# A change to a kernel

A Trainium2 kernel in raw Bass. Each change is traced through the code before it is run; then its result is given, and at the end why.

## The inputs

From the reference program:

~~~python
D_MODEL = 1024
BATCH = 1
SEQ = 256
DEPTH = 2
HEAD_DIM = 64
MOBA_HEADS = D_MODEL // (2 * HEAD_DIM)
NSA_HEADS = D_MODEL // (2 * HEAD_DIM)
NSA_KV_GROUPS = 2
NSA_HPG = NSA_HEADS // NSA_KV_GROUPS
MOBA_BLOCK = 256
MOBA_TOPK = 3
CMP_LEN = 32
CMP_STRIDE = 16
SLC_BLOCK = 64
SLC_TOPN = 16
WINDOW = 512
Q_CHUNK = 128
RMS_EPS = 1e-6
NEG = -1e9
FORCE_BONUS = 1e4
MOBA_W = MOBA_HEADS * HEAD_DIM
NSA_W = NSA_HEADS * HEAD_DIM
KV_W = NSA_KV_GROUPS * HEAD_DIM
SPLITS = [MOBA_W] * 4 + [NSA_W] + [KV_W] * 6 + [3 * NSA_HEADS] + [NSA_W]
D_IN = sum(SPLITS)
GRID_W = 64
NA_HEADS = 16
NA_HEAD_DIM = D_MODEL // NA_HEADS
NA_WIN_H = 8
NA_WIN_W = 16
MLA_HEADS = 16
MLA_Q_LORA = D_MODEL // 4
MLA_KV_LORA = D_MODEL // 8
MLA_NOPE = 64
MLA_ROPE = 32
MLA_V = 64
ROPE_THETA = 10000.0
Q_BLOCK = 128
FFN_DIM = 2816
N_EXPERTS = 8
TOP_K = 2
EXPERT_DIM = 1792
NORM_EPS = 1e-6
_drawn_inputs = setup_inputs
def setup_inputs(seed=0):
    out = dict(first_inputs(seed))
    for name, value in second_inputs(seed + 1).items():
        if name != "x":
            out[name + "_2"] = value
    return out
def setup_inputs(seed=0):
    import zlib
    import numpy as np
    out = dict(_drawn_inputs(seed))
    spreads = {}
    factors = {'pe_k': 8.0,
     'na_rpb_2': 8.0,
     'mla_q_norm_2': 8.0,
     'mla_kv_norm_2': 8.0,
     'final_norm_2': 5.639}
    for name, (base, spread) in spreads.items():
        noise = np.random.default_rng([zlib.crc32(name.encode()), seed]).standard_normal(out[name].shape)
        drawn = base * np.exp(spread * noise) if base else spread * noise
        out[name] = __import__('jax').numpy.asarray(drawn.astype(out[name].dtype))
    for name, factor in factors.items():
        out[name] = (out[name] * factor).astype(out[name].dtype)
    return out
~~~

## The kernel

This version passes the check below. Parts that the changes do not touch are left out, as marked.

~~~python
from contextlib import ExitStack
import numpy as np
import concourse.bass as bass
from concourse import mybir
F32 = mybir.dt.float32
F32R = mybir.dt.float32r
ALU = mybir.AluOpType
ACT = mybir.ActivationFunctionType
AX_X = mybir.AxisListType.X
P = 128
D = 1024
S = 256
MT = S // P
KT = D // P
HD = 64
# ... lines 16 to 115 left out
def ring_plan(size, lengths, released):
# ... lines 117 to 119 left out
    for p in PHASES:
# ... lines 121 to 123 left out
        for _ in range(reps):
# ... lines 125 to 318 left out
def build(nc, dram):
    ctx = ExitStack()
    with ctx:
# ... lines 322 to 338 left out
        par = sb("par", [P, dram["par"].shape[1]])
# ... lines 340 to 387 left out
        xn_l = nc.alloc_sbuf_tensor_at("xn_l", [P, MT, D], F32, offset=y_at)
# ... lines 389 to 400 left out
        xn_n = nc.alloc_sbuf_tensor_at("xn_n", [P, MT, D], F32, offset=nakz_at + 4 * 2 * S * 4)
        take, pos = region(arena)
        xn_f = take("xn_f", [P, MT, D])
# ... lines 404 to 416 left out
        row_no, before, token = rc[:, 0:S], rc[:, S:S + P], rc[:, S + P:S + P + MT]
# ... lines 418 to 441 left out
        PS = ctx.enter_context(nc.psum_tensor("PS", [P, 8, 512], F32))
# ... lines 443 to 447 left out
        def pcol(name, a=0, b=None):
            s0, n = pc[name]
            return par[:, s0 + a:s0 + (n if b is None else b)]
# ... lines 451 to 458 left out
        ident = pcol("ident")
# ... lines 460 to 480 left out
        def mla_pairs():
            out = []
            for half in range(2):
                for m in range(MT):
                    for j in range(4):
                        p = 4 * half + j
                        out.append(dict(
                            half=half, m=m, pair=p, group=2 * half + m, first=j == 0,
# ... lines 489 to 493 left out
        def na_pairs():
            out = []
            for half in range(2):
                for m in range(MT):
                    for j in range(4):
                        p = 4 * half + j
                        first = 2 * 64 if m == 0 else 0
                        out.append(dict(
                            half=half, m=m, pair=p, group=2 * half + m, first=j == 0,
                            q=naq[:, p, m * P:(m + 1) * P], k=nakz[:, p, :, :],
                            v=[[nav[:, t, h * HD:(h + 1) * HD] for t in range(MT)] for h in (2 * p, 2 * p + 1)],
                            bias=[rp[:, j, a, first:first + S] for a in range(2)]))
            return out
        NAPAIRS = na_pairs()
        def lay_pairs():
            out = []
            for gi, (b, m) in enumerate([(b, m) for b in ("sel", "win", "moba") for m in range(2)]):
                nk = (m + 1) * P
                tok = slice(m * P, (m + 1) * P)
                for j in range(4):
                    u = dict(group=gi, branch=b, m=m, first=j == 0, nk=nk)
# ... lines 515 to 542 left out
        def _(sp):
            e = Count(sg)
            def stream(phase, rep, base, stride):
                for i in range(len(STEPS[phase])):
# ... lines 547 to 549 left out
                    src = rep * stride + base + i if not isinstance(rep, int) else base + i
                    sp.dma_start(raw[:, r, :], dram["ws"][src]).then_inc(*e.inc(f"raw_in{r}", 16))
# ... lines 552 to 556 left out
            first = None
            for p in PHASES[:PHASES.index("more")]:
                if p == "pre":
                    e.enter(p)
                    sp.dma_start(par[:], dram["par"]).then_inc(*e.inc("par_in", 16))
                if p == "moe0":
                    first = base
# ... lines 564 to 569 left out
            with sp.Fori(0, MORE) as rep:
                e.enter("more", rep)
                with sp.If(count > rep):
                    which = sp.value_load(over[0:1, bass.ds(rep + 1, 1)], min_val=0, max_val=NEXP - 1)
                    stream("more", which, first, len(STEPS["more"]))
            e.enter("end")
            for i, (m, cols) in enumerate(((0, slice(0, D)), (1, slice(0, 512)), (1, slice(512, D)))):
                sp.wait_ge(*e.at("final", i + 1))
                sp.dma_start(dram["out"][:, m, cols], xn_f[:, m, cols]).then_inc(*e.inc("stored", 16))
            sp.wait_ge(*e.at("stored", 3, 16))
        @block.gpsimd
        def _(pool):
# ... lines 582 to 613 left out
            for name, n in (("x", MT), ("y", 1), ("split_used", SPL)):
                for _ in range(n):
# ... lines 616 to 657 left out
            for c in range(1, ROUNDS):
                positions, rnd = (rank[:, :, c], 0) if c < NEXP else (rank_more[:, c - NEXP, :], 1)
                for m in range(MT):
                    ins = g.tensor_scalar(sel[:, c, m, :], row_no[:, rnd * P:(rnd + 1) * P],
                                          positions[:, m:m + 1], None, ALU.is_equal)
            ins.then_inc(*e.inc("sel"))
            for j, p in enumerate(EXPERTS):
                e.enter(p)
                pool.wait_ge(*e.at("x_turned", 0))
                pool.wait_ge(sg.sem("token_of"), 2)
                g.indirect_dma_start(xt[:], None, x_rows,
                                     bass.IndirectOffsetOnAxis(ap=token_of[:, j + 1:j + 2], axis=0)
                                     ).then_inc(*e.inc("x_in_rows", 16))
            count = overfull(pool)
            for j in range(MORE):
                e.enter("more", j)
                with pool.If(count > j):
                    pool.wait_ge(*e.at("x_turned", 0))
                    g.indirect_dma_start(xt[:], None, x_rows,
                                         bass.IndirectOffsetOnAxis(ap=token_of[:, NEXP + j + 1:NEXP + j + 2], axis=0)
                                         ).then_inc(*e.inc("x_in_rows", 16))
                    pool.wait_ge(*e.at("saved", 1, 16))
            e.enter("end")
            pool.wait_ge(*e.at("row_of", 1))
            pool.wait_ge(*e.at("saved_last", 1, 16))
            every_row = y_rows.rearrange("r p d -> (r p) d")
            for m in range(MT):
                for i, dst in enumerate((ya, yb)):
                    k = MT * i + m
                    g.indirect_dma_start(dst[:, m, :], None, every_row,
                                         bass.IndirectOffsetOnAxis(ap=row_of[:, k:k + 1], axis=0)
                                         ).then_inc(*e.inc(f"y_row{k}", 16))
            rstd(1, [(0, 1, D)])
            rstd_halves(1, 6, "sq", "rstd", "mean_sq")
        @block.tensor
        def _(pe):
            t = nc.tensor
            e = Count(sg)
            def mm3(out, lhs, rhs, start, stop):
                t.matmul(out, lhs[0], rhs[0], start=start, stop=False, skip_group_check=True)
                t.matmul(out, lhs[0], rhs[1], start=False, stop=False, skip_group_check=True)
                return t.matmul(out, lhs[1], rhs[0], start=False, stop=stop, skip_group_check=True)
# ... lines 700 to 705 stand in the diff
                    pe.wait_ge(*e.at(f"bank{b}", used.get(b, 0)))
                used[b] = used.get(b, 0) + 1
            def tok_pieces(n, banks, width, first=True, fresh=False):
                for kh in range(2):
                    w = arrived(n + kh)
                    for ks in ((0, 1), (2, 3)) if fresh else ((0, 1, 2, 3),):
                        if fresh:
                            pe.wait_ge(*e.at("h", 2 * kh + ks[-1] // 2 + 1))
                        for m in range(MT):
                            if kh == 0 and ks[0] == 0 and first:
                                bank_free(banks[m])
                            for k in ks:
                                kt = kh * 4 + k
                                lhs = [a[:, kt, m * P:(m + 1) * P] for a in (hh, hl)]
                                rhs = [a[:, k * width:(k + 1) * width] for a in w]
                                last = mm3(PS[:, banks[m], 0:width], lhs, rhs, kt == 0, kt == KT - 1)
                                if m == MT - 1 and k == 3:
                                    last.then_inc(*e.inc("split_used"))
                                if k % 2 == 1:
                                    yield
            def feat_pieces(n, banks, order=(0, 1, 2, 3), fresh=False):
                for kh in range(2):
                    w = arrived(n + kh)
                    for ks in ((0, 1), (2, 3)) if fresh else ((0, 1, 2, 3),):
                        if fresh:
                            pe.wait_ge(*e.at("h", 2 * kh + ks[-1] // 2 + 1))
                        for i, f in enumerate(order):
                            b = banks[i // 2]
                            if kh == 0 and ks[0] == 0 and i % 2 == 0:
                                bank_free(b)
                            for k in ks:
                                kt = kh * 4 + k
                                lhs = [a[:, k * 512 + f * P:k * 512 + (f + 1) * P] for a in w]
                                last = mm3(PS[:, b, (i % 2) * S:(i % 2 + 1) * S], lhs, (hh[:, kt, :], hl[:, kt, :]),
                                           kt == 0 and i % 2 == 0, kt == KT - 1)
                            if i == 3 and ks[-1] == 3:
                                last.then_inc(*e.inc("split_used"))
                            yield
            def tok_slot(n, banks, width, first=True, fresh=False):
                for _ in tok_pieces(n, banks, width, first, fresh):
                    pass
            def feat_slot(n, banks, order=(0, 1, 2, 3), fresh=False):
                for _ in feat_pieces(n, banks, order, fresh):
                    pass
            def ada(j):
                pe.wait_ge(*e.at("raw_used", [i for i, s in enumerate(STEPS[e.phase]) if s == ("ada", j, 1)][0] + 1))
                bank_free(3)
                a = acc[:, j % 2, :]
                if j % 6 < 4:
                    for c in range(4):
                        last = t.matmul(PS[:, 3, c:c + 1], a[:, c * P:(c + 1) * P], ones[:, 0:1],
                                        start=True, stop=True)
                else:
                    if j % 6 == 4:
                        pe.wait_ge(*e.at("brow", 0 if e.phase == "mla" else j // 6 + (e.phase != "lay0"), 16))
                    t.matmul(PS[:, 3, :], ones[:], a, start=True, stop=False)
# ... lines 762 to 777 stand in the diff
                        part(b, 0)
                    part(b, 1).then_inc(*e.inc("turned"))
            def layer(l):
                e.resume("lay0") if l == 0 else e.enter("lay1")
                used.clear()
                LP = LPS[l]
                unit = 6 if l == 0 else 0
                def cmp1():
                    pe.wait_ge(*e.at("kk", 1))
                    pe.wait_ge(*e.at("ck_in", 1, 16))
                    out = PS[:, 3, 0:6 * T_CMP].rearrange("p (g t) -> p g t", g=6)
                    for i in range(16):
                        last = t.matmul(out, ckb[:, i * P:(i + 1) * P],
                                        kk[:, 0:6, i:i + 8 * (T_CMP - 1) + 1:8], start=i == 0, stop=i == 15)
                    last.then_inc(*e.inc("cmp1"))
                def cmp2():
                    pe.wait_ge(*e.at("cmp_act", 1))
                    pe.sem_inc(settled)
                    for g in range(2):
                        t.matmul(PS[g * HD:(g + 1) * HD, 3, 0:T_CMP], LP["ck2"][0:HD, :],
                                 cw[0:HD, 64 + g * 15:64 + g * 15 + 15], start=True, stop=True)
                    for g in range(2):
                        last = t.matmul(PS[0:T_CMP, 3, 64 + g * HD:64 + (g + 1) * HD],
                                        cw[HD:P, 64 + g * 15:64 + g * 15 + 15], LP["cv2"][HD:P, :],
                                        start=True, stop=True)
                    last.then_inc(*e.inc("cmp2"))
                def cmp_scores():
                    pe.wait_ge(*e.at("cmp_kv", 3))
                    for g in range(2):
                        t.matmul(PS[:, 3, g * HD:(g + 1) * HD], rep_sel[0:T_CMP, g, :],
                                 cw[0:T_CMP, 160 + g * HD:160 + (g + 1) * HD], start=True, stop=True)
                    for m in range(MT):
                        c = P + 2 * m * 64
                        out = PS[:, 3, c:c + P].rearrange("p (g x) -> p g x", g=2)
                        for j in range(4):
                            last = t.matmul(out[:, :, j * 16:j * 16 + T_CMP], qn[:, j, m * P:(m + 1) * P],
                                            cw[:, 128:128 + 2 * T_CMP].rearrange("p (g x) -> p g x", g=2),
                                            start=True, stop=True)
                    last.then_inc(*e.inc("cscores"))
                def cmp_turn():
                    pe.wait_ge(*e.at("cprobs", 2))
                    for m in range(MT):
                        last = t.transpose(PS[:, 3, m * P:(m + 1) * P], ce[:, m, :], ident)
# ... lines 821 to 834 left out
                def turn_probs(i):
# ... lines 836 to 839 left out
                    for c in range(2 * u["nk"] // P):
                        last = t.transpose(PS[:, PS_PT, c * P:(c + 1) * P], lgp[:, i % 3, c * P:(c + 1) * P], ident)
                    last.then_inc(*e.inc("probs_t"))
                def values(i):
                    u = PAIRS[i]
                    pe.wait_ge(*e.at("pt", i + 1))
                    if u["first"] and u["group"] >= 1:
# ... lines 847 to 849 left out
                        for c in range(n):
                            last = t.matmul(PS[:, PS_O, h * HD:(h + 1) * HD],
                                            ptp[:, i % 2, (a * n + c) * P:(a * n + c + 1) * P], u["v"][a][c],
                                            start=c == 0, stop=c == n - 1)
                    last.then_inc(*e.inc("pv"))
                def turn_y(half, m, bank):
                    for q in range(4):
                        kt = 4 * half + q
                        last = t.transpose(PS[:, bank, q * P:(q + 1) * P], y[:, m, kt * P:(kt + 1) * P], ident)
                    last.then_inc(*e.inc("turned"))
                def projections():
                    for s in range(3, 8):
                        b = LAY_BANK[2 * s:2 * s + 2]
                        yield from feat_pieces(2 * s, b) if s in LAY_FEAT else tok_pieces(2 * s, b, 512)
                def out_nsa():
                    for m in range(MT):
                        pe.wait_ge(*e.at("h", 5 + m))
                        for c in range(2):
                            w = arrived(16 + c)
                            b = PS_OUT[m] + c
                            if b not in (1, 3):
                                bank_free(b)
                            for k in range(4):
                                lhs = [a[:, 4 + k, m * P:(m + 1) * P] for a in (hh, hl)]
                                last = mm3(PS[:, b, :], lhs, [a[:, k * 512:(k + 1) * 512] for a in w], k == 0, False)
                                if m == 1 and k == 3:
                                    last.then_inc(*e.inc("split_used"))
                                if k % 2 == 1:
                                    yield
                def out_moba(m):
                    pe.wait_ge(*e.at("h", 7 + m))
                    for c in range(2):
                        if m == 0 and c == 1:
                            pe.wait_ge(*e.at("y", 4))
                            turn_y(0, 1, 5)
                        w = arrived(18 + c)
                        for k in range(4):
                            lhs = [a[:, k, m * P:(m + 1) * P] for a in (hh, hl)]
                            last = mm3(PS[:, PS_OUT[m] + c, :], lhs, [a[:, k * 512:(k + 1) * 512] for a in w],
                                       False, k == 3)
                        if m == 1:
                            last.then_inc(*e.inc("split_used"))
# ... lines 892 to 898 stand in the diff
                    ada(4)
                tok_slot(4, LAY_BANK[4:6], 280)
                if l == 0:
                    ada(5)
                pe.wait_ge(*e.at("lc_in", 0, 16))
                for b in LAY_BANK[1:6]:
                    pe.wait_ge(*e.at(f"bank{b}", 1))
                scores(0)
                fill, out = projections(), out_nsa()
                for i in range(LAY_TICKS):
                    if i == 15:
                        pe.wait_ge(*e.at(f"bank{LAY_BANK[10]}", lay_uses(10)))
                        pe.wait_ge(*e.at(f"bank{LAY_BANK[11]}", lay_uses(11)))
                    if i == 17:
                        pe.wait_ge(*e.at(f"bank{LAY_BANK[12]}", lay_uses(12)))
                        pe.wait_ge(*e.at(f"bank{LAY_BANK[13]}", lay_uses(13)))
                    if i + 1 < LAY_PAIRS:
                        scores(i + 1)
                    if i == 0:
                        if l == 0:
                            pe.wait_ge(*e.at("bank3", 2))
                        cmp1()
                    if i in (2, 5):
                        pe.wait_ge(*e.at("bank3", used[3]))
                    if i == 2:
                        cmp2()
                    if i == 3:
                        cmp_scores()
                    if i == 5:
                        cmp_turn()
                    if i == 9:
                        pe.wait_ge(*e.at("cout_used", 2))
                    if i == 1:
                        pe.wait_ge(*e.at("cmp_u", 1))
                    if i in LAY_ADA and i != 4:
                        ada(unit + LAY_ADA[i])
                    if i == 22:
                        pe.wait_ge(*e.at("y", 3))
                        pe.wait_ge(*e.at("logits", 2 * 23))
                        turn_y(0, 0, 4)
                    if i >= 3 and PAIRS[i - 2]["first"]:
                        values(i - 2)
                    for _ in range(LAY_FILL[i][0]):
                        next(fill)
                    for _ in range(LAY_OUT.get(i, 0) // 2):
# ... lines 944 to 951 left out
                    for _ in range(LAY_FILL[i][1]):
                        next(fill)
                    for _ in range(LAY_OUT.get(i, 0) // 2):
                        next(out)
                    if i == 1 or i >= 1 and not PAIRS[i - 1]["first"]:
# ... lines 957 to 990 left out
            def turn_tokens(k):
                pe.wait_ge(*e.at("x_in_rows", k, 16))
                for kt in range(KT):
                    last = t.transpose(PS[:, 6 + kt // 4, (kt % 4) * P:(kt % 4 + 1) * P],
                                       xt[:, kt * P:(kt + 1) * P], ident)
                last.then_inc(*e.inc("x_turned"))
            def expert(first=False):
# ... lines 998 to 1006 left out
                        last.then_inc(*e.inc("split_used"))
                def turn_act(s):
                    pe.wait_ge(*e.at("act_tok", s + 1))
                    if s >= 1:
                        pe.wait_ge(*e.at("act_lo", s))
                    for f in range(2):
                        last = t.transpose(PS[:, 2, f * P:(f + 1) * P], hb[:, s % 2, f * P:(f + 1) * P], ident)
                    last.then_inc(*e.inc("act_turned"))
                def down(s):
                    w = arrived(moe_down(s))
                    pe.wait_ge(*e.at("act_lo", s + 1))
                    if s == 0:
                        pe.wait_ge(*e.at("y_sb", 1))
                    for k in range(2):
                        for c in range(2):
                            last = mm3(PS[:, 4 + c, :], (eh[:, s % 4, k, :], el[:, s % 4, k, :]),
                                       [a[:, k * D + c * 512:k * D + (c + 1) * 512] for a in w],
                                       s == 0 and k == 0, s == MOE_SLOTS - 1 and k == 1)
                    last.then_inc(*e.inc("split_used"))
                up(0)
                up(1)
                turn_act(0)
                for s in range(2, MOE_SLOTS):
                    up(s)
                    if s == (4 if first else 3):
                        turn_tokens(1)
                    turn_act(s - 1)
                    if first and s == 2:
                        e.resume("go")
                        pe.wait_ge(*e.at("sel", 2))
                        tokens_of(3, range(1, ROUNDS))
                        e.resume("moe0")
                    if s >= MOE_LAG:
                        down(s - MOE_LAG)
                down(MOE_SLOTS - 3)
                turn_act(MOE_SLOTS - 1)
                down(MOE_SLOTS - 2)
                down(MOE_SLOTS - 1)
            def tokens_of(bank, cols):
                for c in cols:
                    for m in range(MT):
                        last = t.matmul(PS[:, bank, 32 + c:33 + c], sel[:, c, m, :], token[:, m:m + 1],
                                        start=m == 0, stop=m == MT - 1)
# ... lines 1050 to 1055 stand in the diff
                t.matmul(PS[:, 3, 0:8], before, ch[0], start=True, stop=True)
                t.matmul(PS[:, 3, 8:16], ones[:], ch[0], start=True, stop=False)
                t.matmul(PS[:, 3, 8:16], before, ch[1], start=False, stop=True).then_inc(*e.inc("ranked"))
                t.matmul(PS[:, 2, 0:8], ones[:], ch[0], start=True, stop=False)
# ... lines 1060 to 1066 stand in the diff
                    e.enter(p)
                    expert()
                count = overfull(pe)
                with pe.Fori(0, MORE) as rep:
                    e.enter("more", rep)
                    with pe.If(count > rep):
                        expert()
                e.enter("end")
                t.matmul(PS[:, 3, 0:1], ident, ones[:, 0:1], start=True, stop=True).then_inc(*e.inc("downs_done"))
            e.enter("pre")
            pe.wait_ge(*e.at("par_in", 1, 16))
            pe.wait_ge(*e.at("consts", 2))
            for j in range(2):
                ada(j)
            e.enter("lay0")
            turn(xn_l)
            e.resume("pre")
            for j in range(2, 4):
                ada(j)
            for l in range(2):
                layer(l)
            def neighbourhood():
                e.enter("na")
                used.clear()
                def scores(i):
                    u = NAPAIRS[i]
                    if i >= 2:
                        pe.wait_ge(*e.at("logits", 2 * (i - 1)))
                    t.matmul(PS[:, PS_S[i % 2], :].rearrange("p (a k) -> p a k", a=2), u["q"], u["k"],
                             start=True, stop=True).then_inc(*e.inc("scores"))
                def turn_probs(i):
                    pe.wait_ge(*e.at("probs", 2 * (i + 1)))
                    if i >= 1:
                        pe.wait_ge(*e.at("pt", i))
                    for c in range(4):
                        last = t.transpose(PS[:, PS_PT, c * P:(c + 1) * P], lgp[:, i % 3, c * P:(c + 1) * P], ident)
                    last.then_inc(*e.inc("probs_t"))
                def values(i):
                    u = NAPAIRS[i]
                    pe.wait_ge(*e.at("pt", i + 1))
                    if u["first"] and u["group"] >= 1:
                        pe.wait_ge(*e.at("o_used", u["group"]))
                    for a in range(2):
                        h = 2 * (u["pair"] % 4) + a
                        for c in range(2):
                            last = t.matmul(PS[:, PS_O, h * HD:(h + 1) * HD],
                                            ptn[:, i % 2, (2 * a + c) * P:(2 * a + c + 1) * P], u["v"][a][c],
                                            start=c == 0, stop=c == 1)
                    last.then_inc(*e.inc("pv"))
                def turn_o(g, bank):
                    pe.wait_ge(*e.at("o_used", g + 1))
                    for q in range(4):
                        last = t.transpose(PS[:, bank, q * P:(q + 1) * P], nao[:, g % 2, q * P:(q + 1) * P], ident)
                    last.then_inc(*e.inc("turned"))
                def projections():
                    for s in range(3, 6):
                        b = LAY_BANK[2 * s:2 * s + 2]
                        yield from feat_pieces(2 * s, b) if s < 5 else tok_pieces(2 * s, b, 512)
                def out_piece(half, m, c):
                    w = arrived(12 + 2 * half + c)
                    if half == 0:
                        bank_free(2 * m + c)
                    for k in range(4):
                        kt = 4 * half + k
                        lhs = [a[:, kt, m * P:(m + 1) * P] for a in (hh, hl)]
                        last = mm3(PS[:, 2 * m + c, :], lhs, [a[:, k * 512:(k + 1) * 512] for a in w],
                                   kt == 0, kt == KT - 1)
                        if k == 3 and m == 1:
                            last.then_inc(*e.inc("split_used"))
                        if k == 3 and half == 1 and m == 0 and c == 1:
                            last.then_inc(*e.inc("out_m0"))
                        if k % 2 == 1:
                            yield
                def out_sums():
                    pe.wait_ge(*e.at("h", 5))
                    for c in range(2):
                        yield from out_piece(0, 0, c)
                    pe.wait_ge(*e.at("h", 6))
                    yield from out_piece(0, 1, 0)
                    pe.wait_ge(*e.at("h", 7))
                    for c in range(2):
                        yield from out_piece(1, 0, c)
                    yield from out_piece(0, 1, 1)
# ... lines 1150 to 1160 stand in the diff
                for b in LAY_BANK[1:6]:
                    pe.wait_ge(*e.at(f"bank{b}", 1))
                scores(0)
                for i in range(NA_TICKS):
                    if i == 7:
                        for q in (6, 7, 8, 9):
                            pe.wait_ge(*e.at(f"bank{LAY_BANK[q]}", lay_uses(q)))
                    if i == 10:
                        for q in (10, 11):
                            pe.wait_ge(*e.at(f"bank{LAY_BANK[q]}", lay_uses(q)))
                    if i + 1 < NA_PAIRS:
                        scores(i + 1)
                    if i == 8:
                        pe.wait_ge(*e.at("bank3", 4))
                        turn_o(0, 3)
                    if i == 10:
                        pe.wait_ge(*e.at("h", 5))
                    if i == 13:
                        pe.wait_ge(*e.at("h", 6))
                    if i in NA_ADA:
                        ada(NA_ADA[i])
                    if i == 11:
                        pe.wait_ge(*e.at("bank3", 5))
                        turn_o(1, 3)
                    if i == 14:
                        pe.wait_ge(*e.at("bank3", 6))
                        turn_o(2, 3)
                    if i >= 3 and NAPAIRS[i - 2]["first"]:
                        values(i - 2)
                    for _ in range(NA_FILL[i][0]):
                        next(fill)
                    for _ in range(NA_OUT.get(i, 0) // 2):
                        next(out)
                    if i < NA_PAIRS:
                        turn_probs(i)
                    for _ in range(NA_FILL[i][1]):
                        next(fill)
                    for _ in range(NA_OUT.get(i, 0) - NA_OUT.get(i, 0) // 2):
                        next(out)
                    if i == 1 or i >= 1 and not NAPAIRS[i - 1]["first"]:
                        values(i - 1)
                next(out)
                turn_o(3, 5)
                for _ in out:
                    pass
# ... lines 1206 to 1212 stand in the diff
                    kt = 4 * half + k
                    last = t.transpose(PS[:, bank, k * P:(k + 1) * P], x[:, m, kt * P:(kt + 1) * P], ident)
                last.then_inc(*e.inc("x_t"))
            def route(m, half):
                pe.wait_ge(*e.at("x_t_sb", half + 1))
                for k in range(4):
                    kt = 4 * half + k
                    last = t.matmul(PS[:, m, 0:NEXP], x_t[m][:, kt, :], rwa[:, kt * NEXP:(kt + 1) * NEXP],
                                    start=kt == 0, stop=kt == KT - 1)
                if half == 1:
                    last.then_inc(*e.inc("router"))
            def latent():
                e.enter("mla")
                used.clear()
                def down():
                    for kh in range(2):
                        w = arrived(kh)
                        for ks in ((0, 1), (2, 3)) if kh == 0 else ((0, 1, 2, 3),):
                            pe.wait_ge(*e.at("h", 2 * kh + ks[-1] // 2 + 1))
                            for m in range(MT):
                                for k in ks:
                                    kt = kh * 4 + k
                                    lhs = [a[:, kt, m * P:(m + 1) * P] for a in (hh, hl)]
                                    last = mm3(PS[:, m, 0:416], lhs, [a[:, k * 416:(k + 1) * 416] for a in w],
                                               kt == 0, kt == KT - 1)
                                if kh == 1 and m == 0:
                                    last.then_inc(*e.inc("down_m0"))
                        last.then_inc(*e.inc("split_used"))
                def q_sums(n):
                    w = arrived(n)
                    for j in range(4):
                        bank_free(j)
                        for a in range(2):
                            f = 2 * j + a
                            for k in range(2):
                                lhs = [x_[:, k * D + f * P:k * D + (f + 1) * P] for x_ in w]
                                last = mm3(PS[:, j, a * S:(a + 1) * S], lhs, (hh[:, k, :], hl[:, k, :]),
                                           k == 0 and a == 0, k == 1)
                        last.then_inc(*e.inc("q_sum" if j < 3 else "split_used"))
                        yield
                def k_sums(half, banks):
                    w = arrived(3)
# ... lines 1255 to 1277 left out
                def turn_probs(i):
# ... lines 1279 to 1281 left out
                    for c in range(4):
                        last = t.transpose(PS[:, PS_PT, c * P:(c + 1) * P], lgp[:, i % 3, c * P:(c + 1) * P], ident)
                    last.then_inc(*e.inc("probs_t"))
                def values(i):
                    u = MLAPAIRS[i]
                    pe.wait_ge(*e.at("pt", i + 1))
                    if u["first"] and u["group"] >= 1:
                        pe.wait_ge(*e.at("o_used", u["group"]))
                    for a in range(2):
                        h = 2 * (u["pair"] % 4) + a
                        for c in range(2):
                            last = t.matmul(PS[:, PS_O, h * HD:(h + 1) * HD],
                                            ptm[:, i % 2, (2 * a + c) * P:(2 * a + c + 1) * P], u["v"][a][c],
                                            start=c == 0, stop=c == 1)
                    last.then_inc(*e.inc("pv"))
                def turn_o(g, bank):
                    pe.wait_ge(*e.at("o_used", g + 1))
                    for q in range(4):
                        last = t.transpose(PS[:, bank, q * P:(q + 1) * P], mo[:, g % 2, q * P:(q + 1) * P], ident)
                    last.then_inc(*e.inc("turned"))
                def out_piece(half, m, c):
                    w = arrived(5 + 2 * half + c)
                    if half == 0:
                        bank_free(2 * m + c)
                    for k in range(4):
                        kt = 4 * half + k
                        lhs = [a[:, kt, m * P:(m + 1) * P] for a in (hh, hl)]
                        last = mm3(PS[:, 2 * m + c, :], lhs, [a[:, k * 512:(k + 1) * 512] for a in w],
                                   kt == 0, kt == KT - 1)
                        if k == 3 and m == 1:
                            last.then_inc(*e.inc("split_used"))
                        if k == 3 and half == 1 and m == 0 and c == 1:
                            last.then_inc(*e.inc("out_m0"))
                        if k % 2 == 1:
                            yield
                def fill():
                    v_sums(1, (2, 3))
                    yield
                    yield from q_sums(4)
                def out():
                    pe.wait_ge(*e.at("h", 5))
                    for c in range(2):
                        yield from out_piece(0, 0, c)
                    pe.wait_ge(*e.at("h", 6))
                    yield from out_piece(0, 1, 0)
                    pe.wait_ge(*e.at("h", 7))
                    for c in range(2):
                        yield from out_piece(1, 0, c)
                    yield from out_piece(0, 1, 1)
# ... lines 1331 to 1343 stand in the diff
                k_sums(0, (4, 5))
                v_sums(0, (6, 7))
                k_sums(1, (0, 1))
                for b in range(2, 8):
                    pe.wait_ge(*e.at(f"bank{b}", 1))
                pe.wait_ge(*e.at("kr_set", 2))
                scores(0)
                fills, outs = fill(), out()
                for i in range(MLA_TICKS):
                    if i == 7:
                        for b in range(4):
                            pe.wait_ge(*e.at(f"bank{b}", used[b]))
                    if i + 1 < NA_PAIRS:
                        scores(i + 1)
                    if i == 7:
                        turn_o(0, 0)
                    if i == 11:
                        turn_o(1, 2)
                    if i == 14:
                        pe.wait_ge(*e.at("bank3", used[3]))
                        turn_o(2, 3)
                    if i >= 3 and MLAPAIRS[i - 2]["first"]:
                        values(i - 2)
                    if i in MLA_FILL:
                        next(fills)
                    for _ in range(MLA_OUT.get(i, 0) // 2):
                        next(outs)
                    if i < NA_PAIRS:
                        turn_probs(i)
                    if i in MLA_ADA:
                        ada(MLA_ADA[i])
                    for _ in range(MLA_OUT.get(i, 0) - MLA_OUT.get(i, 0) // 2):
                        next(outs)
                    if i == 1 or i >= 1 and not MLAPAIRS[i - 1]["first"]:
                        values(i - 1)
                next(outs)
                turn_o(3, 5)
                for _ in range(3):
                    next(outs)
                pe.wait_ge(*e.at("x", 1))
                for half in range(2):
                    turn_x(0, half, 4 + half)
                pe.wait_ge(*e.at("rwb", 1))
                t.matmul(PS[:, 0, 16:24], ones[:], rsum[:, 0:NEXP], start=True, stop=True)
                for _ in outs:
# ... lines 1389 to 1400 left out
        def _(act):
# ... lines 1402 to 1576 left out
            for m in range(MT):
                square(xn_l, m)
# ... lines 1579 to 1591 left out
            def layer(l):
                unit = 6 if l == 0 else 0
                if l == 1:
                    e.resume("lay1")
                    squares_on(xn_l)
# ... lines 1597 to 1718 left out
                a.activation(xn_l[:, 0, :], PS[:, b:b + 2, :].rearrange("p a b -> p (a b)"), ACT.Square,
                             accum_out=st[:, s_sq + 2:s_sq + 3]).then_inc(*e.inc("sq"))
                following, xn = (("lay1", xn_l), ("na", xn_n))[l]
                start(following)
                e.resume(f"lay{l}")
                for c, col in enumerate((3, 7)):
                    act.wait_ge(*e.at("split_used", 19 + c))
                    a.activation(xn_l[:, 1, c * 512:(c + 1) * 512], PS[:, PS_OUT[1] + c, :], ACT.Square,
# ... lines 1727 to 1733 left out
            def neighbourhood():
                e.resume("na")
                squares_on(xn_n)
# ... lines 1737 to 1812 left out
            square(xn_f, 0)
            squares_on(xn_f)
# ... lines 1815 to 1899 left out
            def routing():
                e.enter("rt")
                def square(m):
                    act.wait_ge(*e.at("x", m + 1 - MT))
                    a.activation(xn_f[:, m, :], x[:, m, :], ACT.Square,
# ... lines 1905 to 1909 left out
                def normed(m):
                    act.wait_ge(*e.at("rstd", m + 1))
                    a.activation(xn_f[:, m, :], x[:, m, :], ACT.Copy,
                                 scale=st[:, s_rs + m:s_rs + m + 1]).then_inc(*e.inc("xn"))
                    act.wait_ge(*e.last("xn"))
                    act.dma_start(x_rows[m * P:(m + 1) * P, :], xn_f[:, m, :]).then_inc(*e.inc("saved", 16))
# ... lines 1916 to 1940 left out
            squares_end(xn_f)
        @block.vector
        def _(dve):
# ... lines 1944 to 1950 left out
            def raw_to(n):
                ph = e.phase
                for i in range(done[0], min(n, len(STEPS[ph]))):
# ... lines 1954 to 1960 left out
                    elif step[0] == "ada":
                        _, j, kh = step
# ... lines 1963 to 2099 left out
            def expert(first=False):
# ... lines 2101 to 2105 left out
                for s in range(MOE_SLOTS):
# ... lines 2107 to 2118 left out
                    if first and s == 2:
                        other_tokens()
                    if first and s == 3:
# ... lines 2122 to 2125 left out
            def experts():
# ... lines 2127 to 2161 left out
                expert(first=True)
# ... lines 2163 to 2172 left out
            def place_rows():
# ... lines 2174 to 2187 left out
                first, second = rows[:, 48:50], rows[:, 50:52]
                link(v.tensor_reduce(second, at_, AX_X, ALU.max))
                link(v.tensor_scalar(late, chosen3, -1e5, 1e5, ALU.mult, ALU.add))
                link(v.tensor_tensor(late, late, at_, ALU.add))
                link(v.tensor_reduce(first, late, AX_X, ALU.min))
                v.tensor_copy(row_of[:], rows[:, 48:52]).then_inc(*e.inc("row_of"))
                for i, r in enumerate((first, second)):
# ... lines 2195 to 2209 left out
            for m in range(MT):
                normed(xn_l, m)
            e.resume("pre")
            raw_to(99)
            def layer(l):
# ... lines 2215 to 2222 left out
                norm(xn_l, ab[:, 0, :], ab[:, 1, :])
# ... lines 2224 to 2360 left out
                for g in range(2):
                    src = PS[g * HD:(g + 1) * HD, b, :].rearrange("p (w s) -> p w s", w=2)
                    link(v.tensor_copy(kk[0:HD, g:g + 4:3, :], src[:, :, 0:S:2]))
                    ins = v.tensor_copy(kk[HD:P, g:g + 4:3, :], src[:, :, 1:S:2])
# ... lines 2365 to 2423 left out
                following, xn = (("lay1", xn_l), ("na", xn_n))[l]
# ... lines 2425 to 2442 left out
            def neighbourhood():
                e.resume("na")
                make_ab(1, pcol("bcol", 0, 16))
                norm(xn_n, ab[:, 0, :], ab[:, 1, :])
# ... lines 2447 to 2494 left out
                hand_on("ffn", xn_f)
# ... lines 2496 to 2502 left out
            norm(xn_f, ab[:, 0, :], ab[:, 1, :])
# ... lines 2504 to 2689 left out
            for m in range(MT):
                dve.wait_ge(*e.at("rstd", m + 1))
                for cols in (slice(0, D),) if m == 0 else (slice(0, 512), slice(512, D)):
                    v.scalar_tensor_tensor(out=xn_f[:, m, cols], in0=x[:, m, cols],
# ... lines 2694 to 2697 left out
def tables():
# ... lines 2699 to 2702 left out
    c["ident"] = np.eye(P, dtype=f)
# ... lines 2704 to 2718 left out
    second = (p >= HD)[:, None]
    j = np.arange(4)[None, :]
    c["qsc_m"] = (-QS / slopes[np.where(second, 2 * j + 1, 2 * j)]).astype(f)
    c["qsc_n"] = (-QS / slopes[np.where(second, 4 + j, j)]).astype(f)
# ... lines 2723 to 2730 left out
    first = np.clip(col - 8, 0, 48)[:, None]
    kc = np.arange(64)[None, :]
    c["namask"] = np.where((kc >= first) & (kc < first + 16), 0.0, FAR).astype(f)
# ... lines 2734 to 2747 left out
def kernel(**inputs):
# ... lines 2749 to 2826 left out
    def rows64(w, first):
        out = np.zeros((P, w.shape[1]), f)
        out[first:first + HD] = w
# ... lines 2830 to 2839 left out
    par_names = ["ident", "kcos", "ksin", "lower", "lpall", "bcol", "cc",
# ... lines 2841 to 2847 left out
    arrays = {
        "ws": ws,
        "x": a["x"][0].reshape(MT, P, D).transpose(1, 0, 2),
        "par": np.concatenate([c[n] for n in par_names], axis=1),
# ... lines 2852 to 2864 left out
    dram = {k: nc.dram_tensor(f"in_{k}", v.shape, F32, kind="ExternalInput").ap() for k, v in arrays.items()}
    dram["out"] = nc.dram_tensor("out_0", (P, MT, D), F32, kind="ExternalOutput").ap()
# ... lines 2867 to 2871 left out
~~~

## The check

Each version is built for the chip and then run in the instruction-level simulator with its race detector on. The run must end, and the outputs must be finite and agree with the reference within bounds. A version can fail by a data race, a semaphore race, a deadlock, NaN or inf, wrong values, a read of memory that it has not written, or a refusal by the build. The simulator fills memory that was never written with NaN and refuses most reads of bytes that still belong to an earlier tile.

## Change 1, to the kernel above

~~~diff
--- before.py
+++ after.py
@@ -700,6 +700,9 @@
             def arrived(n):
                 pe.wait_ge(*e.at("raw_used", STEP_OF_SPLIT[e.phase][n] + 1))
                 return wh[:, SPL_AT[e.phase][n], :], wl[:, RAW_AT[e.phase][STEP_OF_SPLIT[e.phase][n]], :]
+            def keep_warm(n, bank):
+                for _ in range(n):
+                    t.matmul(PS[:, bank, :], ident, par[:, 0:512], start=True, stop=True)
             used = {}
             def bank_free(b):
                 if used.get(b, 0):
@@ -762,16 +765,18 @@
                     c = (j % 6 - 4) * 512
                     last = t.matmul(PS[:, 3, :], ones[0:1, :], brow[0:1, c:c + 512], start=False, stop=True)
                 last.then_inc(*e.inc("ada_sum"))
-            def turn(src, banks_free=4):
+            def turn(src, banks_free=4, first=0, second=0, bank=0):
                 def part(b, m):
                     for k in range(2):
                         kt = 2 * b + k
                         c = (k * 2 + m) * P
                         last = t.transpose(PS[:, 4 + b, c:c + P], src[:, m, kt * P:(kt + 1) * P], ident)
                     return last
+                keep_warm(first, 4)
                 pe.wait_ge(*e.at("xn", 1))
                 for b in range(banks_free):
                     part(b, 0)
+                keep_warm(second, bank)
                 pe.wait_ge(*e.at("xn", 2))
                 for b in range(4):
                     if b >= banks_free:
@@ -892,7 +897,8 @@
                     if m == 0:
                         last.then_inc(*e.inc("out_m0"))
                 if l == 1:
-                    turn(xn_l)
+                    turn(xn_l, first=4)
+                keep_warm(2, 3)
                 feat_slot(0, LAY_BANK[0:2], fresh=True)
                 feat_slot(2, LAY_BANK[2:4])
                 if l == 0:
@@ -1050,6 +1056,7 @@
                 last.then_inc(*e.inc("tokens"))
             def experts():
                 e.enter("go")
+                keep_warm(3, 5)
                 pe.wait_ge(*e.at("rc", 0, 16))
                 pe.wait_ge(*e.at("chosen", 0))
                 ch = [rw[:, 240 + m * 8:248 + m * 8] for m in range(MT)]
@@ -1060,7 +1067,9 @@
                 t.matmul(PS[:, 2, 0:8], ones[:], ch[1], start=False, stop=True).then_inc(*e.inc("counted"))
                 pe.wait_ge(*e.at("sel", 1))
                 tokens_of(4, [0])
+                keep_warm(8, 5)
                 turn_tokens(1)
+                keep_warm(5, 5)
                 e.enter("moe0")
                 expert(first=True)
                 for p in EXPERTS[1:]:
@@ -1150,11 +1159,13 @@
                     pe.wait_ge(*e.at("h", 8))
                     for c in range(2):
                         yield from out_piece(1, 1, c)
-                turn(xn_n)
+                turn(xn_n, first=4)
+                keep_warm(2, 3)
                 tok_slot(0, LAY_BANK[0:2], 512, fresh=True)
                 feat_slot(2, LAY_BANK[2:4])
                 feat_slot(4, LAY_BANK[4:6])
                 ada(0)
+                keep_warm(3, 4)
                 fill, out = projections(), out_sums()
                 for _ in range(NA_AHEAD):
                     next(fill)
@@ -1206,7 +1217,8 @@
             neighbourhood()
             e.enter("ffn")
             used.clear()
-            turn(xn_f)
+            turn(xn_f, second=4, bank=0)
+            keep_warm(2, 3)
             ffn()
             def turn_x(m, half, bank):
                 for k in range(4):
@@ -1331,13 +1343,17 @@
                     pe.wait_ge(*e.at("h", 8))
                     for c in range(2):
                         yield from out_piece(1, 1, c)
+                keep_warm(5, 3)
                 turn(xn_m, 2)
+                keep_warm(1, 3)
                 down()
                 for m in range(MT):
+                    keep_warm(1 + m, 3)
                     pe.wait_ge(*e.at("cn", m + 1))
                     for k in range(4):
                         last = t.transpose(PS[:, 4 + m, k * P:(k + 1) * P], cn[:, m, k * P:(k + 1) * P], ident)
                     last.then_inc(*e.inc("c_t"))
+                keep_warm(3, 3)
                 pe.wait_ge(*e.at("c", 2))
                 for _ in q_sums(2):
                     pass
~~~

### Trace

1. The hunks, in order.
 - Hunk 1 adds `keep_warm(n, bank)`: n matmuls over all 512 columns of `PS[:, bank, :]`, with `ident` stationary and `par[:, 0:512]` moving. It has no wait and no increment.
 - Hunk 2 gives `turn` warm matmuls into bank 4 before `xn` 1 (`first`), and into `bank` before `xn` 2 (`second`).
 - Hunk 3, in `layer`: `turn(xn_l, first=4)` for l == 1, and `keep_warm(2, 3)` for both layers before `feat_slot(0, ...)`.
 - Hunk 4, `experts`: 3 into bank 5 at entry.
 - Hunk 5, `experts`: 8 and 5 into bank 5 around `turn_tokens(1)`.
 - Hunk 6, `neighbourhood`: 4 into bank 4 in `turn`, 2 into bank 3, and 3 into bank 4 after `ada(0)`.
 - Hunk 7, before `ffn()`: 4 into bank 0 inside `turn`, then 2 into bank 3.
 - Hunk 8, `latent`: 5, 1, 1, 2 and 3 matmuls into bank 3.

2. Are the operands legal and written? The output is [128, 512] fp32, which is 2048 bytes, one whole bank. The contraction is 128 partitions. `par` is filled by `sp.dma_start(par[:], dram["par"])`, and PE passes `pe.wait_ge(*e.at("par_in", 1, 16))` before any `ada`, so before every `keep_warm`. `ident` is a slice of `par`. The width of `par` is not printed; it joins `ident` (128 columns) with many other tables. No fault shows there.

3. Accumulation state. Each warm matmul has `start=True`, which clears the has_written bits of the whole bank on the quadrants it writes, all four here. The Trainium skill (PSUM page) adds that it overwrites the data as well. So a bank named in a call must hold neither an open sum nor a finished sum that nobody has read. Each call must therefore stand behind a wait on the bank's last reader. `keep_warm` has no such wait, so its neighbours must supply it.

4. Hunk 3 with l == 0. The PE program at the start, in order:
 - `for j in range(2): ada(j)`
 - `e.enter("lay0")`, `turn(xn_l)`
 - `e.resume("pre")`, `for j in range(2, 4): ada(j)`
 - `layer(0)`.

 The uses of bank 3 by `ada`, with `bank_free(3)` waiting for earlier uses:
 - j = 0: `used` is empty, no wait, count becomes 1.
 - j = 1: waits `bank3` 1, count becomes 2.
 - j = 2: waits `bank3` 2, count becomes 3.
 - j = 3: waits `bank3` 3, so the sum of j = 2 has been read; count becomes 4.

 With j % 6 = 3, `ada(3)` then writes four columns `PS[:, 3, c:c + 1]` for c = 0 to 3 and increments `ada_sum`. Its reader's release would be `bank3` 4. No line of `ada` waits for that.

5. Does anything between `ada(3)` and the new matmuls wait for that read? `layer(0)` begins with `e.resume("lay0")`, `used.clear()`, `LP = LPS[l]` and `unit = 6`. Then come nested definitions whose bodies do not run yet. The first executed code after them is `if l == 1: turn(...)`, skipped for l == 0, and then `keep_warm(2, 3)`. `used.clear()` even drops the count 4. The left-out lines 821 to 834 stand between `cmp_turn` and `turn_probs`, among the definitions. `e.resume` selects the phase for counting; its body is left out, but the code calls it without a wait argument. No printed wait covers `bank3` 4.

6. Could the earlier `turn(xn_l)` supply the order? Its waits on `xn` 1 and 2 are passed before `ada(2)` and `ada(3)` are issued, so they say nothing about the read of the j = 3 sum. Could `raw_used` inside `ada(3)`? It is passed before that sum exists. Neither closes the question.

7. How did the old code stay safe? Its next instruction was `feat_slot(0, LAY_BANK[0:2], fresh=True)`, which waits `e.at("h", 1)`. `h` comes from `norm(xn_l, ab[:, 0, :], ab[:, 1, :])`, and `ab` holds shift and scale, 2 × 1024 values, which match the four 512-wide column sums of `ada` 0 to 3. So `h` 1 stands behind the read of bank 3, and the later `ada(4)` is safe although `used` was cleared. The new `keep_warm(2, 3)` is placed in front of exactly that wait.

8. What happens on the machine. The PE queue completes matmuls in program order, so the warm ones follow `ada(3)` directly. The reader is another engine: PE cannot read PSUM, and GpSimd has no access to it. It must wait for the fourth `ada_sum` and then read columns 0 to 3 of bank 3. That wait is satisfied by the same matmul that lets the warm ones start. The write of columns 0 to 511 and the read of columns 0 to 3 are unordered, on one bank and all quadrants. The skill's PSUM page describes this as a bank collision; besides, the read can get `ident.T @ par` instead of the ada sum. This is a data race on every schedule.

9. Hunk 3 with l == 1. Bank 4 before `xn` 1: `turn_y(0, 0, 4)` was its last printed write, and `out_moba` waits `h` 7 and then `h` 8, so its reader appears done. Bank 3 is written after `xn` 2, and `xn` needs the residual of both token halves. No fault is found there.

10. Hunks 4 and 5. Bank 5 is not among the banks `tokens_of(4, [0])` (4), `ranked` (3), `counted` (2) or `turn_tokens` (6 and 7) use. `down` in `expert` starts banks 4 and 5 with its own `start`, later on the same engine. Earlier readers of bank 5 (`turn_x(0, 1, 5)`) are partly in left-out code.

11. Hunk 6. `keep_warm(3, 4)` comes after `feat_slot(4, LAY_BANK[4:6])` and before the waits on `LAY_BANK[1:6]`. If one of those six banks is 4, an unread sum is lost. `LAY_BANK` is left out, so this stays open. The 2 into bank 3 follow `xn` 2, as in step 9.

12. Hunk 7. Bank 0 is written after `xn` 1, whose half-0 residual consumed banks 0 and 1; bank 3 after `xn` 2. Both appear ordered. Hunk 8 has `keep_warm(5, 3)` before `turn(xn_m, 2)`, hence before any `xn` wait of the phase. Who last read bank 3 in the phase before is left out, so this is a second open suspicion.

13. Weighing. The fault of steps 4 to 8 is met first, in the opening of the kernel, and depends on no left-out constant: bank 3 is literal in both `ada` and the call. The bank-4 call in `neighbourhood` and the bank-3 call in `latent` are possible only, and later. Added PE work has no semaphore, so neither a deadlock nor a semaphore race arises from it. Wrong values could follow too, but the race detector should report the unordered write and read of bank 3 first. The forecast is a data race.

Verdict before the run: it fails with a data race (chance of passing: 6 in 100).

### Result

The version failed with a data race.

~~~text
PsumBankConflict: PSUM bank conflict (core 0): Activation READ(PS) and the earlier PE WRITE(PS) both use PSUM bank 3, partitions 0-31, and nothing orders them: the earlier instruction is PE instruction #34 and engine Activation is only synchronized with PE instructions through #32.
Prior Instruction I-1407 :  PE Matmult out=[dt.float32@PS_set+1536:[[4096, 128], [1, 512]]] in=[dt.float32@par_59_set:[[771, 128], [1, 512]], dt.float32@par_59_set:[[771, 128], [1, 128]]] start_tensor_calc=True stop_tensor_calc=True tile_size=(128, 128) tile_position=(0, 0) 
Current Instruction I-9718 : ACT Activation wait:S[ada_sum]>=4 out=[dt.float32@modc_61_set+28:[[48, 128], [1, 4]]] in=[dt.float32@PS_set+1536:[[4096, 128], [1, 4]], 0, 1, 0] func=ActivationFunctionType.Copy  update:S[bank3]++1
~~~

## Trying a fix

Steps 4 to 8 found this. PE instruction #34 is a `keep_warm(2, 3)` matmul; the Activation read waiting for `ada_sum` 4 is `ada(3)`'s reader and releases `bank3`. PE must await that fourth release. Step 12's possible twin gets a wait too, and step 11's gets one only if `used` counts bank 4.

~~~diff
--- before.py
+++ after.py
@@ -1093,4 +1093,5 @@
             for j in range(2, 4):
                 ada(j)
+            pe.wait_ge(*e.at("bank3", 4))
             for l in range(2):
                 layer(l)
@@ -1166,4 +1167,6 @@
                 feat_slot(4, LAY_BANK[4:6])
                 ada(0)
+                if used.get(4, 0):
+                    pe.wait_ge(*e.at("bank4", used[4]))
                 keep_warm(3, 4)
                 fill, out = projections(), out_sums()
@@ -1344,4 +1347,5 @@
                     for c in range(2):
                         yield from out_piece(1, 1, c)
+                pe.wait_ge(*e.at("bank3", 0))
                 keep_warm(5, 3)
                 turn(xn_m, 2)
~~~

The fourth `bank3` release comes after the Activation read, so the warm matmuls of `layer(0)` can no longer meet it. Of PE it needs nothing behind `ada(3)`, already issued, so no deadlock arises. The other waits count only uses already made. The main risk is a second unordered reader hidden by the first, in left-out `ffn` or routing code that releases a bank under another semaphore. Chance of passing: 77 in 100.

The patched version failed with a data race.

~~~text
PsumBankConflict: PSUM bank conflict (core 0): Activation READ(PS) and the earlier PE WRITE(PS) both use PSUM bank 5, partitions 0-31, and nothing orders them: the earlier instruction is PE instruction #4595 and engine Activation is only synchronized with PE instructions through #4590. Two engines may not access one 2048-byte PSUM bank within the same 32-partition quadrant at the same time, reads included and whether or not their bytes overlap (here partitions 0-127 on PE and 0-127 on Activation): the bank is one single-ported RAM per partition and the hardware does not arbitrate. On trn2 the NEFF runs to completion and NRT reports TRAINIUM_NC_ERROR_TYPE_PSUM_COLLISION (NRT_EXEC_COMPLETED_WITH_ERR, code 1004), a colliding read can return corrupted data and a colliding Activation or DVE write is mostly dropped; measured for every pairing of a PE write, an Activation read or write and a DVE read or write in one block, clean across quadrants and across banks. Order the two with a semaphore wait, or put them on different banks. (neuron-cc's scheduler fences such pairs, in a pass concours
~~~

### A second try, on top of the first

The first race is gone; one it hid now shows in bank 5. The message, cut at its end, has PE write #4595 and Activation ordered only through #4590. That gap of five fits `keep_warm(5, 5)` behind the last transpose of `turn_tokens(1)`, which increments `x_turned`. The reader is left out; likely it is the uniform save of a previous expert's sum, since `down(0)` awaits `y_sb` 1 even in `moe0` before starting banks 4 and 5. The warm matmuls pass no such wait. A repair must keep them clear of that read. Bank 6 is rewritten by `turn_tokens(1)` anyway, so all warm calls there take bank 6, and the last five move in front of those transposes, ahead of `x_turned`.

~~~diff
--- before.py
+++ after.py
@@ -1057,5 +1057,5 @@
             def experts():
                 e.enter("go")
-                keep_warm(3, 5)
+                keep_warm(3, 6)
                 pe.wait_ge(*e.at("rc", 0, 16))
                 pe.wait_ge(*e.at("chosen", 0))
@@ -1068,7 +1068,6 @@
                 pe.wait_ge(*e.at("sel", 1))
                 tokens_of(4, [0])
-                keep_warm(8, 5)
+                keep_warm(13, 6)
                 turn_tokens(1)
-                keep_warm(5, 5)
                 e.enter("moe0")
                 expert(first=True)
~~~

No warm matmul touches bank 5 any more, so the reported pair cannot recur wherever its reader stands. In bank 6 the tokens' transposes follow on the same engine and overwrite all columns they need before `x_turned`. The new risk is an earlier reader of bank 6 in left-out routing code that is still running at the entry of `experts`; the router's waits on `x_t_sb` likely cover it. Chance of passing: 83 in 100.

The patched version passed the check.

The pass shows both reported conflicts gone. Bank 3 is cured by a wait, bank 5 by moving the writes; the patched version was not run on a chip. The reader of bank 5 stands in left-out lines and was guessed; the message as printed gives only its engine. Nor does it name the call that made write #4595: the gap of five fits `keep_warm(5, 5)` but does not prove it, and the three calls of `experts` were moved together. The guard for `keep_warm(5, 3)` was not tested alone and may add more order than needed. Given up: the last five warm matmuls no longer stand between `turn_tokens(1)` and `moe0`.

## Why change 1 failed

The messages and the PSUM page of the Trainium skill give the rule for both faults: two engines on one bank and quadrant must be ordered, reads included. Before the change, `feat_slot(0, LAY_BANK[0:2], fresh=True)` came next, and its wait on `h` 1 likely stood behind the bank 3 read, through `ab`; the lines that build `ab` for `lay0` are left out.

The second fault falls under the same rule in `experts`. Before the change, the code printed there wrote nothing to bank 5 ahead of `down(0)`, which first waits for `y_sb` 1. Which read that wait covers is in left-out code. If a reader waits only for an increment that PE makes before the filler, the filler is ordered with it only when PE waits for that read first. The other way is to put the filler before the increment that the reader waits for.

On a chip the skill page gives `PSUM_COLLISION` and wrong data when the accesses overlap, and for bank 3 `start=True` overwrites the sums if the warm matmul comes first. So results on a chip could be wrong; no version was run on one.

The trace in hindsight. The forecast was right about the first failure. Steps 4 to 8 decided it.

Step 10 named bank 5 and left its readers partly open; it ended there without a verdict. The first patched run found a second race on that bank, so step 13's list of later suspects, bank 4 in `neighbourhood` and bank 3 in `latent`, missed one.

One false count: step 11 says "those six banks" straight after `LAY_BANK[1:6]`, which has five entries; six are in `LAY_BANK[0:6]`, the slots filled before.

The patched version passes with `turn(xn_f, second=4, bank=0)`, which step 12 judged ordered. It adds a wait in front of `keep_warm(5, 3)`, so its pass does not tell whether that call was safe without it. Step 7's link from `h` 1 through `ab`, and the residual arguments of steps 9 and 12, rested partly on left-out lines.

To carry over. When filler matmuls without waits are added, find for each call the accesses that other engines make to the same PSUM bank in the same quadrants. An access before the filler needs a wait on PE that covers it; an access after it must wait for an increment that PE makes once the filler is done. A PE wait that comes just after the call, or a use count that `used.clear()` has dropped, does not hold the filler back from an earlier read.
